# A change to a kernel

A Trainium2 kernel in raw Bass. Each change is traced through the code before it is run; then its result is given, and at the end why.

## The inputs

From the reference program:

~~~python
D_MODEL = 2048
BATCH = 1
SEQ = 256
DEPTH = 1
HEAD_DIM = 128
A_HEADS = 12
DILATED_PATTERNS = ((128, 1), (512, 4), (2048, 16))
B_HEADS = 8
M_HEADS = 4
M_HEAD_DIM = 256
MEM_LEN = 256
A_WIDTH = A_HEADS * HEAD_DIM
B_WIDTH = B_HEADS * HEAD_DIM
M_WIDTH = M_HEADS * M_HEAD_DIM
N_BRANCH = 3
BLK = 128
REL_BUCKETS = 32
REL_MAX_DIST = 2048
EPS = 1e-6
IN_WIDTHS = (A_WIDTH, A_WIDTH, A_WIDTH, A_WIDTH,
             B_WIDTH, B_WIDTH, B_WIDTH, B_WIDTH, B_HEADS,
             M_WIDTH, M_WIDTH, N_BRANCH * D_MODEL)
IN_COLS = 4 * A_WIDTH + 4 * B_WIDTH + B_HEADS + 2 * M_WIDTH + N_BRANCH * D_MODEL
kernel_name = "hybrid_gated_dilated_fox_memory_block"
_drawn_inputs = setup_inputs
def setup_inputs(seed: int = 0) -> dict:
    key = jax.random.key(seed)
    ks = jax.random.split(key, 20)
    f32 = jnp.float32
    def gain(k, shape):
        return 1.0 + 0.02 * jax.random.normal(k, shape, f32)
    return {
        "x": jax.random.normal(ks[0], (BATCH, SEQ, D_MODEL), f32),
        "mem": jax.random.normal(ks[1], (BATCH, MEM_LEN, D_MODEL), f32),
        "norm_g": gain(ks[2], (DEPTH, D_MODEL)),
        "mem_norm_g": gain(ks[3], (DEPTH, D_MODEL)),
        "w_in": jax.random.normal(ks[4], (DEPTH, D_MODEL, IN_COLS), f32) * D_MODEL ** -0.5,
        "b_forget": jnp.linspace(2.0, 6.0, B_HEADS, dtype=f32)[None]
                    + 0.1 * jax.random.normal(ks[5], (DEPTH, B_HEADS), f32),
        "b_gate": 0.02 * jax.random.normal(ks[6], (DEPTH, N_BRANCH, D_MODEL), f32),
        "rel_bias": 0.1 * jax.random.normal(ks[7], (REL_BUCKETS, A_HEADS), f32),
        "q_norm_a": gain(ks[8], (DEPTH, HEAD_DIM)),
        "k_norm_a": gain(ks[9], (DEPTH, HEAD_DIM)),
        "q_norm_b": gain(ks[10], (DEPTH, HEAD_DIM)),
        "k_norm_b": gain(ks[11], (DEPTH, HEAD_DIM)),
        "q_norm_m": gain(ks[12], (DEPTH, M_HEAD_DIM)),
        "k_norm_m": gain(ks[13], (DEPTH, M_HEAD_DIM)),
        "w_mem_kv": jax.random.normal(ks[14], (DEPTH, D_MODEL, 2 * M_WIDTH), f32) * D_MODEL ** -0.5,
        "w_proj_a": jax.random.normal(ks[15], (DEPTH, A_WIDTH, D_MODEL), f32) * A_WIDTH ** -0.5,
        "w_proj_b": jax.random.normal(ks[16], (DEPTH, B_WIDTH, D_MODEL), f32) * B_WIDTH ** -0.5,
        "w_proj_m": jax.random.normal(ks[17], (DEPTH, M_WIDTH, D_MODEL), f32) * M_WIDTH ** -0.5,
        "w_out": jax.random.normal(ks[18], (DEPTH, D_MODEL, D_MODEL), f32) * D_MODEL ** -0.5,
    }
def setup_inputs(seed=0):
    import zlib
    import numpy as np
    out = dict(_drawn_inputs(seed))
    spreads = {}
    factors = {'norm_g': 8.0,
     'mem_norm_g': 8.0,
     'b_gate': 8.0,
     'rel_bias': 8.0,
     'q_norm_a': 8.0,
     'k_norm_a': 8.0,
     'q_norm_b': 8.0,
     'k_norm_b': 8.0,
     'q_norm_m': 8.0,
     'k_norm_m': 8.0}
    for name, (base, spread) in spreads.items():
        noise = np.random.default_rng([zlib.crc32(name.encode()), seed]).standard_normal(out[name].shape)
        drawn = base * np.exp(spread * noise) if base else spread * noise
        out[name] = __import__('jax').numpy.asarray(drawn.astype(out[name].dtype))
    for name, factor in factors.items():
        out[name] = (out[name] * factor).astype(out[name].dtype)
    return out
~~~

## The kernel

This version passes the check below. Parts that the changes do not touch are left out, as marked.

~~~python
import math
import numpy as np
import concourse.bass as bass
from concourse import mybir
from concourse.alu_op_type import AluOpType as ALU
F32 = mybir.dt.float32
F32R = mybir.dt.float32r
ACT = mybir.ActivationFunctionType
AX = mybir.AxisListType
P = 128
D = 2048
S = 256
TT = S // P
KT = D // P
CW = 512
A_HEADS, B_HEADS, M_HEADS, HD, MD = 12, 8, 4, 128, 256
AW, BW, MW = A_HEADS * HD, B_HEADS * HD, M_HEADS * MD
A0 = 0
B0 = 4 * AW
F0 = B0 + 4 * BW
M0 = F0 + B_HEADS
G0 = M0 + 2 * MW
NCOLS = G0 + 3 * D
EPS = 1e-6
MASKED = 1e30
LK = 4
UK = 2
RING = 4
CU = KT // UK
BODY_U = 4 * CU
PROJ_K = (MW // P, AW // P, BW // P)
MERGE_U = 3 * CU + sum(PROJ_K) // UK
M_GROUPS = MW // CW
A_GROUPS = AW // CW
B_GROUPS = BW // CW
AB_GROUPS = A_GROUPS + B_GROUPS
GROUPS = M_GROUPS + AB_GROUPS
NCH = D // CW
OZ_M, OZ_A, OZ_B = 0, PROJ_K[0], PROJ_K[0] + PROJ_K[1]
SEG = 3 * P
S_SCORES = (0, 1)
S_PROBT = (9, 10)
S_PV = 14
S_QT, S_KT = 15, 23
S_OZT = 20
U_Z = (2, 3)
U_LOGITS = (3, 5)
U_PROBS = (4, 6)
U_COPY = (12, 13)
U_OZ = (17, 18)
U_SQ = (10, 18)
U_NORM = (13, 21)
U_EVAC = (18, 26)
U_SPLIT = (23, 24)
U_V = (27, 28)
def last_use(slot, n):
    return max(x for x in range(n) if x % RING == slot)
def x_evac(s):
    return {0: (0,), 1: (1, 2), 2: (3, 4), 3: (5, 6), 4: (7,)}.get(s, ())
def hybrid_block(nc, x, mem, norm_g, mem_norm_g, w_in, b_forget, b_gate, rel_bias,
                 q_norm_a, k_norm_a, q_norm_b, k_norm_b, q_norm_m, k_norm_m,
                 w_mem_kv, w_proj_a, w_proj_b, w_proj_m, w_out, consts, onehot, out):
    def sb(name, shape, dt=F32):
        return nc.alloc_sbuf_tensor(name, shape, dt)
    hT = [sb("hT_hi", [P, KT, S], F32R), sb("hT_lo", [P, KT, S], F32R)]
    mT = [sb("mT_hi", [P, KT, S], F32R), sb("mT_lo", [P, KT, S], F32R)]
    ozT = [sb("ozT_hi", [P, sum(PROJ_K), S], F32R), sb("ozT_lo", [P, sum(PROJ_K), S], F32R)]
    raw = sb("w_raw", [P, RING, LK, CW])
    whi = sb("w_hi", [P, RING, UK, CW], F32R)
    wlo = sb("w_lo", [P, RING, UK, CW], F32R)
    group = sb("group", [P, 8 * 1024])
    def part(at, n):
        return group[:, at:at + n]
    qT = part(0, 1024).rearrange("p (b s) -> p b s", b=4)
    kT = part(1024, 1024).rearrange("p (b s) -> p b s", b=4)
# ... lines 76 to 81 left out
    mem_sb = part(0, 2 * D).rearrange("p (t c) -> p t c", t=TT)
# ... lines 83 to 91 left out
    ident = cst[:, 0:P]
# ... lines 93 to 106 left out
    half = sb("half", [P, 8])
    gx = sb("gx", [P, KT])
# ... lines 109 to 118 left out
    inv = sb("inv", [P, 8])
    spare = sb("spare", [P, 2])
    rden = sb("rden", [P, 8])
    rel_dram = nc.dram_tensor("rel_by_distance", (A_HEADS, SEG), F32, kind="Internal").ap()
    crow_dram = nc.dram_tensor("forget_sums", (B_HEADS, S), F32, kind="Internal").ap()
    bias_dram = nc.dram_tensor("bias_tiles", (AB_GROUPS, P, 4, SEG), F32, kind="Internal").ap()
    acc = [[nc.alloc_psum_tensor(f"acc{c}{t}", [P, CW], F32) for t in range(TT)] for c in range(2)]
    side = [nc.alloc_psum_tensor(f"side{i}", [P, CW], F32) for i in range(4)]
    x_banks = side + acc[1] + side[0:2]
    sem = nc.alloc_semaphore
    load_in = [sem(f"load_in{i}") for i in range(RING)]
    x_in = [sem(f"x_in{i}") for i in range(TT)]
    gx_in, mem_in = sem("gx_in"), sem("mem_in")
    ident_in, cst_in = sem("ident_in"), sem("cst_in")
    small_in, wf_in = sem("small_in"), sem("wf_in")
    hi_done, lo_done, unit_used = sem("hi_done"), sem("lo_done"), sem("unit_used")
    chunk_taken = sem("chunk_taken")
    scores_done, logits_done, probs_done = sem("scores_done"), sem("logits_done"), sem("probs_done")
    probT_done, probT_copied, pv_done = sem("probT_done"), sem("probT_copied"), sem("pv_done")
    inv_done, rden_done, oz_done = sem("inv_done"), sem("rden_done"), sem("oz_done")
    ozT_done, oz_hi, oz_lo = sem("ozT_done"), sem("oz_hi"), sem("oz_lo")
    squares, sums, means, roots = sem("squares"), sem("sums"), sem("means"), sem("roots")
    qkT_done, qkT_evac = sem("qkT_done"), sem("qkT_evac")
    z_tanh, gains_set = sem("z_tanh"), sem("gains_set")
    bias_in, bias_out = sem("bias_in"), sem("bias_out")
    gb_in, gate_tanh = sem("gb_in"), sem("gate_tanh")
    mixed, mergedT_done, m_hi, m_lo = sem("mixed"), sem("mergedT_done"), sem("m_hi"), sem("m_lo")
    res_in, out_sem = sem("res_in"), sem("out_sem")
    pre = {n: sem("pre_" + n) for n in (
# ... lines 148 to 150 left out
    def at(n, k):
        return n + k
    x_v = x.rearrange("b (t p) d -> (b t) p d", p=P)
    mem_v = mem.rearrange("b (t p) d -> (b t) p d", p=P)
# ... lines 155 to 162 left out
    def body_chunks(kind, b):
        if kind == "m":
            return [(w_in_v[:, :, M0:], b * CW), (w_kv_v, b * CW), (w_kv_v[:, :, MW:], b * CW),
                    (w_in_v[:, :, M0 + MW:], b * CW)]
        if kind == "a":
            return [(w_in_v[:, :, A0 + i * AW:], b * CW) for i in range(4)]
        return [(w_in_v[:, :, B0 + i * BW - A_GROUPS * CW:], b * CW) for i in range(4)]
    block = nc.Block()
    with block as block:
        @block.sync
        def _(sp):
            sp.dma_start(ident, consts[:, 0:P]).then_inc(ident_in, 16)
            for t in range(TT):
                sp.dma_start(raw[:, 2 + t].rearrange("p k c -> p (k c)"), x_v[t]).then_inc(x_in[t], 16)
            def load(view, col, k, slot):
                sp.dma_start(raw[:, slot], view[:, k:k + LK, bass.ds(col, CW)]).then_inc(load_in[slot], 16)
            def loads(chunks, u0, before):
                i = 0
                for view, col, tiles in chunks:
                    for k in range(0, tiles, LK):
                        slot = i % RING
                        if i >= RING:
                            sp.wait_ge(lo_done, at(u0, 2 * (i - RING) + 2))
                        elif before is not None:
                            sp.wait_ge(lo_done, at(u0, 2 * (last_use(slot, before) - before) + 2))
                        elif slot >= 2:
                            sp.wait_ge(pre["xT"], 8)
                            sp.wait_ge(pre["sumx"], slot - 1)
                        load(view, col, k, slot)
                        if before is None and i in (1, 3):
                            sp.dma_start(mem_sb[:, i // 2], mem_v[i // 2]).then_inc(mem_in, 16)
                        if before is None and i == 3:
                            sp.dma_start(cst[:, P:], consts[:, P:]).then_inc(cst_in, 16)
                        i += 1
            def body(kind, b, u0, before):
                loads([(w, c, KT) for w, c in body_chunks(kind, b)], u0, before)
            for b in range(M_GROUPS):
                body("m", b, b * BODY_U, None if b == 0 else 2 * CU)
            ab0 = M_GROUPS * BODY_U
            body("a", 0, ab0, 2 * CU)
            with sp.Fori(1, A_GROUPS) as b:
                body("a", b, ab0 + b * BODY_U, 2 * CU)
            with sp.Fori(A_GROUPS, AB_GROUPS) as b:
                body("b", b, ab0 + b * BODY_U, 2 * CU)
            def merge(n, first, u0, before):
                c = (n - first) * CW
                views = [(w_in_v[:, :, G0 + i * D:], KT) for i in (2, 0, 1)]
                views += [(w_pm, PROJ_K[0]), (w_pa, PROJ_K[1]), (w_pb, PROJ_K[2])]
                loads([(w[:, :, first * CW:], c, tiles) for w, tiles in views], u0, before)
            m0 = GROUPS * BODY_U
            merge(0, 0, m0, 2 * CU)
            with sp.Fori(1, NCH) as n:
                merge(n, 1, m0 + n * MERGE_U, MERGE_U // 2)
            loads([(w_o, n * CW, KT) for n in range(NCH)], m0 + NCH * MERGE_U, MERGE_U // 2)
        @block.gpsimd
        def _(pool):
            pool.memset(half[:], -0.5).then_inc(pre["half"], 1)
            pool.wait_ge(pre["half"], 1)
            pool.memset(rel[32:33, :], 1.0).then_inc(pre["rel"], 1)
            pool.wait_ge(pre["rel"], 1)
            pool.wait_ge(pre["meanx"], 1)
            pool.tensor_tensor(rsx[:, 0:2], msx[:, 0:2], half[:, 0:2], ALU.pow).then_inc(pre["rootx"], 1)
            for i in range(2 * M_GROUPS):
                pool.wait_ge(means, i + 1)
                pool.tensor_tensor(rs[:, 0:4], ms[:, 0:4], half[:, 0:4], ALU.pow).then_inc(roots, 1)
                if i == 0:
                    pool.wait_ge(pre["meanm"], 1)
                    pool.wait_ge(pre["rootx"], 1)
                    pool.tensor_tensor(rsx[:, 2:4], msx[:, 2:4], half[:, 0:2], ALU.pow).then_inc(pre["rootm"], 1)
            with pool.Fori(2 * M_GROUPS, 2 * GROUPS) as i:
                pool.wait_ge(means, i + 1)
                pool.tensor_tensor(rs[:], ms[:], half[:], ALU.pow).then_inc(roots, 1)
        @block.scalar
        def _(act):
            def hi(u0, s, lc, before=BODY_U):
                ld = s // 2
                slot = ld % RING
                act.wait_ge(load_in[slot], at(16 * lc[slot], 16 * (ld // RING + 1)))
                if s >= RING:
                    act.wait_ge(unit_used, at(u0, s - RING + 1))
                elif not (isinstance(u0, int) and u0 == 0):
                    act.wait_ge(unit_used, at(u0, last_use(s, before) - before + 1))
                act.activation(whi[:, s % RING], raw[:, slot, UK * (s % 2):UK * (s % 2) + UK], ACT.Copy)\
                   .then_inc(hi_done, 1)
            act.dma_start(gx[:], norm_g.rearrange("l (p k) -> (l p) k", k=KT)).then_inc(gx_in, 16)
            act.dma_start(gm[:], mem_norm_g.rearrange("l (p k) -> (l p) k", k=KT)).then_inc(gx_in, 16)
            with nc.allow_non_contiguous_dma(reason="vectors of a few hundred words, once"):
                for i, (g, w) in enumerate(((q_norm_a, 1), (k_norm_a, 1), (q_norm_b, 1), (k_norm_b, 1),
                                            (q_norm_m, 2), (k_norm_m, 2))):
                    col = i if w == 1 else 4 + 2 * (i - 4)
                    act.dma_start(gains[:, col:col + w], g.rearrange("l (h p) -> p (l h)", p=P))\
                       .then_inc(small_in, 16)
            act.dma_start(rel[0:32, :], rel_bias).then_inc(small_in, 16)
            act.dma_start(oh[:], onehot).then_inc(small_in, 16)
            act.dma_start(bf[:], b_forget.to_broadcast([P, B_HEADS])).then_inc(small_in, 16)
            act.wait_ge(gx_in, 32)
            act.activation(spare[:, 0:1], gx[:, 0:1], ACT.Tanh)
            def tokens_hi(j):
                act.wait_ge(pre["xT"], j + 1)
                for i in range(2):
                    k = 2 * j + i
                    o = act.activation(hT[0][:, k], x_banks[j][:, i * S:(i + 1) * S], ACT.Copy, scale=gx[:, k:k + 1])
                o.then_inc(pre["x_hi"], 1)
            def beside_first(s):
                if s in (12, 13):
                    t = s - 12
                    if t:
                        act.wait_ge(pre["summ"], t)
                    act.activation(waste, mem_sb[:, t], ACT.Square, accum_out=ssx[:, 2 + t:3 + t])\
                       .then_inc(pre["summ"], 1)
                if s == 1:
                    with nc.allow_non_contiguous_dma(reason="eight columns, once"):
                        act.dma_start(wf[:], w_in_v[:, :, F0:F0 + B_HEADS]).then_inc(wf_in, 16)
                for r in range(2):
                    for j in range(4):
                        if s == 7 + 3 * r + j // 2:
                            act.wait_ge(pre["mTp"], 4 * r + j + 1)
                            for i in range(2):
                                k = 8 * r + 2 * j + i
                                o = act.activation(mT[0][:, k], side[j][:, i * S:(i + 1) * S], ACT.Copy,
                                                   scale=gm[:, k:k + 1])
                            o.then_inc(pre["mT_hi"], 1)
                if s == 9:
                    act.wait_ge(wf_in, 16)
                    act.activation(wf_hi, wf[:], ACT.Copy).then_inc(pre["wf_hi"], 1)
                if s == 17:
                    act.wait_ge(pre["vneg"], 1)
                    act.activation(ls[3][:], ls[2][:], ACT.Exp).then_inc(pre["e"], 1)
                if s == 15:
                    act.wait_ge(pre["dvec"], 1)
                    act.activation(dvec, side[2][0:A_HEADS, 0:SEG], ACT.Copy).then_inc(pre["dvec_sb"], 1)
                    act.wait_ge(pre["dvec_sb"], 1)
                    act.dma_start(rel_dram, dvec).then_inc(pre["dvec_out"], 16)
                if s == 19:
                    act.wait_ge(pre["u"], 1)
                    act.activation(ls[5][:], ls[4][:], ACT.Ln).then_inc(pre["ln"], 1)
                if s == 18:
                    act.wait_ge(pre["dvec_out"], 16)
                    for g in range(A_GROUPS):
                        for c0, n, d0 in ((0, 2 * P, 0), (P, P, 2 * P)):
                            src = bass.AP(rel_dram.tensor, g * 4 * SEG + P - 1 + c0, [[SEG, 4], [-1, P], [1, n]])
                            act.dma_start(bias_dram[g, :, :, d0:d0 + n].rearrange("p h c -> h p c"), src)\
                               .then_inc(bias_out, 16)
                if s == 25:
                    act.wait_ge(pre["crow_sb"], 1)
                    act.dma_start(crow_dram, cT).then_inc(pre["crow_out"], 16)
                if s == 27:
                    act.wait_ge(pre["crow_out"], 16)
                    for i in range(B_GROUPS):
                        act.dma_start((bias, probs)[i][:, :, 0:S], crow_dram[4 * i:4 * i + 4].rearrange("(o h) c -> o h c", o=1)
                                      .to_broadcast([P, 4, S])).then_inc(pre["crow_in"], 16)
                if s == 31:
                    for i in range(B_GROUPS):
                        act.wait_ge(pre["fbias"], 2 * i + 2)
                        act.dma_start(bias_dram[A_GROUPS + i], (bias, probs)[i]).then_inc(bias_out, 16)
            def square(kind, w, c, norm, t):
                act.wait_ge(unit_used, CU * c + CU)
                if isinstance(norm, int) and norm == 1:
                    act.wait_ge(pre["rootm"], 1)
                if isinstance(norm, int) and norm == 0:
                    act.wait_ge(pre["rootx"], 1)
                else:
                    act.wait_ge(qkT_done, at(2 * norm, 0))
                r = t + (TT if kind == "m" and w else 0)
                act.activation(qn[:, t], acc[w][t][:], ACT.Square, scale=rsx[:, r:r + 1]).then_inc(squares, 1)
            def z_post(g, t):
                act.wait_ge(unit_used, BODY_U * g + BODY_U)
                if isinstance(g, int) and g == 0:
                    act.wait_ge(pre["halfx"], 1)
                else:
                    act.wait_ge(ozT_done, at(2 * g, 0))
                act.activation(silz[:, t], acc[1][t][:], ACT.Tanh, scale=hrx[:, t:t + 1]).then_inc(z_tanh, 1)
            def evac(kind, norm, which, bank, g):
                dst = (qT, kT)[which]
# ... lines 337 to 352 left out
            def exps(kind, a, step):
# ... lines 354 to 363 left out
                else:
                    for h in (2 * step, 2 * step + 1):
                        for i, c0, n in ((2 * h, 0, 2 * P), (2 * h + 1, 2 * P, P)):
                            o = act.activation(probs[:, h, c0:c0 + n], probs[:, h, c0:c0 + n], ACT.Exp,
                                               bias=rmin[:, i:i + 1], scale=-1.0, accum_out=den[:, i:i + 1])
                o.then_inc(probs_done, 1)
            def split_oz(k0, a, bank):
                act.wait_ge(ozT_done, at(2 * a, bank + 1))
                act.wait_ge(pre["fb"], 1)
                act.activation(ozT[0][:, bass.ds(k0 + 2 * bank, 2)], side[bank][:], ACT.Copy).then_inc(oz_hi, 1)
            def attention(kind, a, k0, s):
                if s in U_PROBS:
                    exps(kind, a, U_PROBS.index(s))
                if s in U_SPLIT:
                    split_oz(k0, a, U_SPLIT.index(s))
            def body(kind, g, b, lc, attn):
                u0 = g * BODY_U
                for s in range(BODY_U):
                    if attn is None:
                        for j in x_evac(s):
                            tokens_hi(j)
                    hi(u0, s, lc)
                    if attn is None:
                        beside_first(s)
                    else:
                        if s in U_Z:
                            z_post(attn[1], U_Z.index(s))
                        attention(*attn, s)
                    for w in range(2):
                        for t in range(TT):
                            if s == U_SQ[w] + t:
                                square(kind, w, 4 * g + w, 2 * g + w, t)
                            if s == U_EVAC[w] + t:
                                evac(kind, 2 * g + w, w, t, g)
                    if attn is not None and kind == "ab" and s == 11:
                        if not (isinstance(b, int) and b == 0):
                            act.wait_ge(logits_done, at(2 * g, 0))
                            act.dma_start(bias, bias_dram[bass.ds(b, 1)].rearrange("g p h c -> (g p) h c"))\
                               .then_inc(bias_in, 16)
                        else:
                            act.wait_ge(bias_out, 16 * (2 * A_GROUPS + B_GROUPS))
                            act.dma_start(bias, bias_dram[0]).then_inc(bias_in, 16)
# ... lines 406 to 415 left out
            def merged_split(n, bank):
                act.wait_ge(mergedT_done, at(2 * n, bank + 1))
                act.wait_ge(unit_used, M_GROUPS * BODY_U)
                act.activation(mT[0][:, bass.ds(4 * n + 2 * bank, 2)], side[bank][:], ACT.Copy).then_inc(m_hi, 1)
            def merge(n, attn):
                lc = [base[s] + n * merge_l[s] for s in range(RING)]
                for s in range(MERGE_U):
# ... lines 423 to 429 left out
                    if s == 7:
# ... lines 431 to 435 left out
                        else:
                            act.wait_ge(chunk_taken, 2 * (4 * GROUPS + 6 * n))
                            for i, src in enumerate((2, 0, 1)):
                                act.dma_start(gate_b[:, i], b_gate[0, src:src + 1, bass.ds(n * CW, CW)]
                                              .to_broadcast([P, CW])).then_inc(gb_in, 16)
                    for i in range(3):
                        for t in range(TT):
# ... lines 443 to 452 left out
            for n in range(NCH):
                act.dma_start(res[n], x_c[:, :, n * CW:(n + 1) * CW]).then_inc(res_in, 16)
            for s in range(NCH * CU):
                hi(u0, s, lc, MERGE_U)
                if s in (4, 5):
                    merged_split(NCH - 1, s - 4)
                if s >= CU and s % CU == 5:
                    n = s // CU - 1
                    act.wait_ge(chunk_taken, 2 * (4 * GROUPS + 6 * NCH + n + 1))
                    act.dma_start(out_v[:, :, n * CW:(n + 1) * CW], res[n]).then_inc(out_sem, 16)
            for t in range(TT):
                act.wait_ge(chunk_taken, 2 * (4 * GROUPS + 6 * NCH + NCH - 1) + t + 1)
                act.dma_start(out_v[:, t, (NCH - 1) * CW:], res[NCH - 1][:, t]).then_inc(out_sem, 16)
            act.wait_ge(out_sem, 16 * (NCH + 1))
        @block.vector
        def _(dve):
            def lo(u0, s):
                dve.wait_ge(hi_done, at(u0, s + 1))
                dve.tensor_tensor(wlo[:, s % RING], raw[:, (s // 2) % RING, UK * (s % 2):UK * (s % 2) + UK],
                                  whi[:, s % RING].bitcast(F32), ALU.subtract).then_inc(lo_done, 1)
            def chain(name, n, ins):
                ins.then_inc(pre[name], 1)
                dve.wait_ge(pre[name], n)
            for t in range(TT):
                dve.wait_ge(x_in[t], 16)
                if t:
                    dve.wait_ge(pre["sumx"], t)
                xr = raw[:, 2 + t].rearrange("p k c -> p (k c)")
                dve.tensor_tensor_reduce(out=waste, in0=xr, in1=xr, scale=1.0, scalar=0.0, op0=ALU.mult,
                                         op1=ALU.add, accum_out=ssx[:, t:t + 1]).then_inc(pre["sumx"], 1)
            dve.wait_ge(gx_in, 32)
            def tokens_lo(j):
                dve.wait_ge(pre["x_hi"], j + 1)
                for i in range(2):
                    k = 2 * j + i
                    o = dve.scalar_tensor_tensor(hT[1][:, k], x_banks[j][:, i * S:(i + 1) * S], gx[:, k:k + 1],
                                                 hT[0][:, k].bitcast(F32), ALU.mult, ALU.subtract)
                o.then_inc(pre["x_lo"], 1)
            def norm_sums(g, norm, kind):
                heads, dim = (4, HD) if kind == "ab" else (2, MD)
                dve.wait_ge(squares, at(2 * norm, 2))
                dve.reduce_sum(ss[:, 0:2 * heads], qn.rearrange("p t (h d) -> p (t h) d", d=dim), AX.X)\
                   .then_inc(sums, 1)
                dve.wait_ge(sums, at(norm, 1))
                dve.tensor_scalar(ms[:, 0:2 * heads], ss[:, 0:2 * heads], 1.0 / dim, EPS, ALU.mult, ALU.add)\
                   .then_inc(means, 1)
            def normalise(kind, norm, w, t):
                heads, dim = (4, HD) if kind == "ab" else (2, MD)
                dve.wait_ge(roots, at(norm, 1))
                if isinstance(norm, int) and norm == 1:
                    dve.wait_ge(pre["rootm"], 1)
                r = rs[:, t * heads:(t + 1) * heads].rearrange("p (h o) -> p h o", o=1).to_broadcast([P, heads, dim])
                x = t + (TT if kind == "m" and w else 0)
                dve.scalar_tensor_tensor(qn[:, t].rearrange("p (h d) -> p h d", d=dim),
                                         acc[w][t][:].rearrange("p (h d) -> p h d", d=dim), rsx[:, x:x + 1], r,
                                         ALU.mult, ALU.mult).then_inc(chunk_taken, 1)
            def silu(g, t):
                dve.wait_ge(z_tanh, at(2 * g, t + 1))
                dve.scalar_tensor_tensor(silz[:, t], silz[:, t], 1.0, acc[1][t][:], ALU.add, ALU.mult)\
                   .then_inc(chunk_taken, 1)
# ... lines 513 to 527 left out
            def copy_probT(kind, a, step):
                dve.wait_ge(probT_done, at(2 * a, step + 1))
                if kind == "m":
                    o = dve.tensor_copy(probs_m[:, step].rearrange("p t c -> p (t c)"), side[step][:])
                else:
                    for h in (2 * step, 2 * step + 1):
                        o = dve.tensor_copy(probs[:, h], side[h][:, 0:SEG])
                o.then_inc(probT_copied, 1)
            def half_inverse(kind, a):
                n = 8 if kind == "ab" else 4
                dve.wait_ge(probs_done, at(2 * a, 2))
                dve.reciprocal(inv[:, 0:n], den[:, 0:n]).then_inc(inv_done, 1)
                dve.wait_ge(inv_done, at(a, 1))
                for t in range(TT):
                    first = t if kind == "m" else 1 - t
                    o = dve.tensor_scalar(rden[:, first:n:2], inv[:, first:n:2], hrx[:, t:t + 1], None, ALU.mult)
                o.then_inc(rden_done, 1)
# ... lines 545 to 561 left out
            def split_oz(k0, a, bank):
                dve.wait_ge(oz_hi, at(2 * a, bank + 1))
                dve.tensor_tensor(ozT[1][:, bass.ds(k0 + 2 * bank, 2)], side[bank][:].rearrange("p (k s) -> p k s", k=2),
                                  ozT[0][:, bass.ds(k0 + 2 * bank, 2)].bitcast(F32), ALU.subtract).then_inc(oz_lo, 1)
            def attention(kind, a, k0, s):
                if s in U_LOGITS:
                    logits(kind, a, U_LOGITS.index(s))
                if s in U_COPY:
                    copy_probT(kind, a, U_COPY.index(s))
                if s == U_COPY[1] + 1:
                    half_inverse(kind, a)
                if s in U_OZ:
                    gate_output(kind, a, U_OZ.index(s))
                if s in U_SPLIT:
                    split_oz(k0, a, U_SPLIT.index(s))
# ... lines 577 to 589 left out
            def beside_first(s):
# ... lines 591 to 605 left out
                if s == 8:
                    dve.wait_ge(pre["rootx"], 1)
                    dve.tensor_scalar(hrx[:], rsx[:, 0:2], 0.5, None, ALU.mult).then_inc(pre["halfx"], 1)
                if s == 9:
                    dve.wait_ge(pre["wf_hi"], 1)
                    dve.tensor_tensor(wf_lo, wf[:], wf_hi.bitcast(F32), ALU.subtract).then_inc(pre["wf_lo"], 1)
                for r in range(2):
                    for j in range(4):
                        if s == 7 + 3 * r + j // 2:
                            dve.wait_ge(pre["mT_hi"], 4 * r + j + 1)
                            for i in range(2):
                                k = 8 * r + 2 * j + i
                                o = dve.scalar_tensor_tensor(mT[1][:, k], side[j][:, i * S:(i + 1) * S],
                                                             gm[:, k:k + 1], mT[0][:, k].bitcast(F32),
                                                             ALU.mult, ALU.subtract)
                            o.then_inc(pre["mT_lo"], 1)
                if s == 14:
                    dve.wait_ge(pre["fbT"], 1)
# ... lines 624 to 649 left out
                    dve.tensor_copy(cT, side[1][0:B_HEADS, 0:S]).then_inc(pre["crow_sb"], 1)
                if s in (29, 30):
                    dve.wait_ge(pre["crow_in"], 16 * B_GROUPS)
                    dve.wait_ge(pre["ccol_sb"], 1)
                    dve.wait_ge(cst_in, 16)
                    forget_bias(s - 29)
            def body(kind, g, attn, b=None):
                u0 = g * BODY_U
                for s in range(BODY_U):
                    if attn is None:
                        for j in x_evac(s):
                            tokens_lo(j)
                    lo(u0, s)
                    if s == 9 and kind == "ab":
                        dve.wait_ge(qkT_evac, at(4 * g, 0))
                        dve.wait_ge(pre["gains"], 1)
                        dve.tensor_copy(gcur[:, 0:1], gq[:, bass.ds(b, 1)])
                        dve.tensor_copy(gcur[:, 1:2], gk[:, bass.ds(b, 1)]).then_inc(gains_set, 1)
                    if attn is None:
                        beside_first(s)
                    else:
                        for t in range(TT):
                            if s == U_Z[t] + 1:
                                silu(attn[1], t)
                        attention(*attn, s)
                    for w in range(2):
                        if s == U_SQ[w] + 1:
                            norm_sums(g, 2 * g + w, kind)
                        for t in range(TT):
                            if s == U_NORM[w] + t:
                                normalise(kind, 2 * g + w, w, t)
                    if s in U_V:
                        t = U_V.index(s)
                        dve.wait_ge(unit_used, at(u0, 3 * CU))
                        if attn is not None:
                            dve.wait_ge(pv_done, at(2 * g, 0))
                        else:
                            dve.wait_ge(pre["summ"], TT)
                        r = t + (TT if kind == "m" else 0)
                        dve.tensor_scalar(v_sb[:, t], acc[0][t][:], rsx[:, r:r + 1], None, ALU.mult)\
                           .then_inc(chunk_taken, 1)
            body("m", 0, None)
            body("m", 1, ("m", 0, OZ_M))
            body("ab", 2, ("m", 1, OZ_M + 4), 0)
            with dve.Fori(1, AB_GROUPS) as b:
                body("ab", b + M_GROUPS, ("ab", b + M_GROUPS - 1, OZ_A + 4 * (b - 1)), b)
            m0 = GROUPS * BODY_U
            c0 = 4 * GROUPS
            def mix_last(n, t, c):
                dve.wait_ge(unit_used, m0 + n * MERGE_U + MERGE_U)
                dve.wait_ge(gate_tanh, at(6 * n, 6))
                dve.wait_ge(mixed, at(4 * n, 2))
                dve.scalar_tensor_tensor(product[:, t], gates[2][:, t], 1.0, acc[1][t][:], ALU.add, ALU.mult)\
                   .then_inc(chunk_taken, 1)
                dve.wait_ge(chunk_taken, at(2 * c, t + 1))
                dve.tensor_tensor(merged[:, t], merged[:, t], product[:, t], ALU.add).then_inc(mixed, 1)
            def merged_split(n, bank):
                dve.wait_ge(m_hi, at(2 * n, bank + 1))
                dve.tensor_tensor(mT[1][:, bass.ds(4 * n + 2 * bank, 2)], side[bank][:].rearrange("p (k s) -> p k s", k=2),
                                  mT[0][:, bass.ds(4 * n + 2 * bank, 2)].bitcast(F32), ALU.subtract).then_inc(m_lo, 1)
            def merge(n, attn):
                u0, c = m0 + n * MERGE_U, c0 + 6 * n
                for s in range(MERGE_U):
# ... lines 713 to 723 left out
                    for i in range(3):
                        for t in range(TT):
                            if s == 8 * i + 10 + t:
                                dve.wait_ge(unit_used, at(u0, (i + 1) * CU))
                                dve.wait_ge(gb_in, at(48 * n, 48))
                                if attn:
# ... lines 730 to 733 left out
                    if s in (30, 31):
                        t = s - 30
                        dve.wait_ge(unit_used, at(u0, 3 * CU + PROJ_K[0] // UK))
                        dve.wait_ge(gate_tanh, at(6 * n, 2))
                        if attn:
# ... lines 739 to 741 left out
                        dve.scalar_tensor_tensor(merged[:, t], gates[0][:, t], 1.0, acc[1][t][:],
                                                 ALU.add, ALU.mult).then_inc(chunk_taken, 1)
                    if s in (36, 37):
                        t = s - 36
                        dve.wait_ge(unit_used, at(u0, MERGE_U - PROJ_K[2] // UK))
                        dve.wait_ge(gate_tanh, at(6 * n, 4))
                        dve.scalar_tensor_tensor(product[:, t], gates[1][:, t], 1.0, acc[0][t][:],
                                                 ALU.add, ALU.mult).then_inc(chunk_taken, 1)
                        dve.wait_ge(chunk_taken, at(2 * c, 9 + t))
                        dve.tensor_tensor(merged[:, t], merged[:, t], product[:, t], ALU.add).then_inc(mixed, 1)
# ... lines 752 to 756 left out
            def result(n, t):
                dve.wait_ge(unit_used, u0 + (n + 1) * CU)
                dve.wait_ge(res_in, 16 * NCH)
                dve.scalar_tensor_tensor(res[n][:, t], acc[n % 2][t][:], 0.5, res[n][:, t], ALU.mult, ALU.add)\
                   .then_inc(chunk_taken, 1)
            for s in range(NCH * CU):
                lo(u0, s)
                if s < TT:
                    mix_last(NCH - 1, s, c - 1)
                if s in (4, 5):
                    merged_split(NCH - 1, s - 4)
                if s >= CU and s % CU in (2, 3):
                    result(s // CU - 1, s % CU - 2)
            for t in range(TT):
                result(NCH - 1, t)
        @block.tensor
        def _(pe):
            def unit(u0, s, x_pair, k, banks, first, last):
                pe.wait_ge(lo_done, at(u0, s + 1))
                for j in range(UK):
                    for t in range(TT):
                        tok = slice(t * P, (t + 1) * P)
                        hi, lo = x_pair[0][:, k + j, tok], x_pair[1][:, k + j, tok]
                        pe.matmul(banks[t][:], hi, whi[:, s % RING, j], start=first and j == 0, stop=False)
                        pe.matmul(banks[t][:], hi, wlo[:, s % RING, j], start=False, stop=False)
                        o = pe.matmul(banks[t][:], lo, whi[:, s % RING, j], start=False, stop=last and j == UK - 1)
                o.then_inc(unit_used, 1)
            def chunk_free(c):
                pe.wait_ge(chunk_taken, at(2 * c, -2))
            def transposes(banks, src, done):
                for blk in range(4):
                    for t in range(TT):
                        c0 = (blk % 2) * S + t * P
                        o = pe.transpose(banks[blk // 2][:, c0:c0 + P], src[:, t, blk * P:(blk + 1) * P], ident)
                    if blk % 2:
                        o.then_inc(done, 1)
# ... lines 793 to 808 left out
            def probT(kind, a, step):
                pe.wait_ge(probs_done, at(2 * a, step + 1))
                if kind == "m":
                    for t in range(TT):
                        for k in range(TT):
                            c0 = (2 * t + k) * P
                            o = pe.transpose(side[step][:, c0:c0 + P], probs_m[:, step, t, k * P:(k + 1) * P], ident)
                else:
                    for h in (2 * step, 2 * step + 1):
                        for c0 in range(0, SEG, P):
                            o = pe.transpose(side[h][:, c0:c0 + P], probs[:, h, c0:c0 + P], ident)
                o.then_inc(probT_done, 1)
# ... lines 821 to 840 left out
            def attention(kind, a, k0, s):
                for step in range(2):
                    if s == S_SCORES[step]:
                        scores(kind, a, step)
                    if s == S_PROBT[step]:
                        probT(kind, a, step)
                if s == S_PV:
                    pv(kind, a, 0)
                    pv(kind, a, 1)
                if s == S_OZT:
                    pe.wait_ge(oz_done, at(2 * a, 2))
                    transposes(side[0:2], silz, ozT_done)
            def tokens_T(t, js):
                xk = raw[:, 2 + t].rearrange("p q c -> p (q c)").rearrange("p (i k) -> p k i", k=KT)
                for j in js:
                    if j >= 6 and t == 0:
                        pe.wait_ge(pre["x_lo"], j - 5)
                    for i in range(2):
                        c0 = i * S + t * P
                        o = pe.transpose(x_banks[j][:, c0:c0 + P], xk[:, 2 * j + i], ident)
                    if t == TT - 1:
                        o.then_inc(pre["xT"], 1)
            pe.wait_ge(ident_in, 16)
            for t in range(TT):
                pe.wait_ge(x_in[t], 16)
                tokens_T(t, range(6))
            def beside_first(s):
                if s == 1:
                    for t in range(TT):
                        tokens_T(t, range(6, 8))
                if s in (6, 9):
                    r = (6, 9).index(s)
                    pe.wait_ge(mem_in, 16 * TT)
                    pe.wait_ge(*((pre["mT_lo"], 4) if r else (pre["x_lo"], 8)))
                    for k in range(8 * r, 8 * r + 8):
                        bank = side[(k % 8) // 2]
                        for t in range(TT):
                            mk = mem_sb[:, t].rearrange("p (i k) -> p k i", k=KT)
                            c0 = (k % 2) * S + t * P
                            o = pe.transpose(bank[:, c0:c0 + P], mk[:, k], ident)
                        if k % 2:
                            o.then_inc(pre["mTp"], 1)
                if s == 12:
                    pe.wait_ge(pre["mT_lo"], 8)
                    pe.wait_ge(pre["wf_lo"], 1)
                    for k in range(KT):
                        dst = side[0][0:B_HEADS, 0:S]
                        pe.matmul(dst, wf_hi[:, k], hT[0][:, k], start=k == 0, stop=False)
                        pe.matmul(dst, wf_hi[:, k], hT[1][:, k], start=False, stop=False)
                        o = pe.matmul(dst, wf_lo[:, k], hT[0][:, k], start=False, stop=k == KT - 1)
                    o.then_inc(pre["fbT"], 1)
                if s == 13:
                    pe.wait_ge(small_in, 16 * 9)
                    pe.wait_ge(pre["rel"], 1)
                    pe.matmul(side[2][0:A_HEADS, 0:SEG], rel[:], oh[:], start=True, stop=True)\
                      .then_inc(pre["dvec"], 1)
                if s == 15:
                    pe.wait_ge(pre["fbT_sb"], 1)
                    for t in range(TT):
                        o = pe.transpose(side[1][:, t * B_HEADS:(t + 1) * B_HEADS], fbT[:, t * P:(t + 1) * P],
                                         ident[0:B_HEADS, 0:B_HEADS])
                    o.then_inc(pre["fb"], 1)
                    pe.wait_ge(pre["dvec_sb"], 1)
                if s == 22:
                    pe.wait_ge(cst_in, 16)
                    pe.wait_ge(pre["lf"], 1)
                    pe.matmul(side[0][:, 0:B_HEADS], tri[:, 0:P], ls[7][:, 0], start=True, stop=True)
                    pe.matmul(side[0][:, B_HEADS:2 * B_HEADS], tri[:, P:S], ls[7][:, 0], start=True, stop=False)
                    pe.matmul(side[0][:, B_HEADS:2 * B_HEADS], tri[:, 0:P], ls[7][:, 1], start=False, stop=True)
                    pe.matmul(side[1][0:B_HEADS, 0:S], ls[7][:, 0], tri, start=True, stop=False)
                    pe.matmul(side[1][0:B_HEADS, P:S], ls[7][:, 1], tri[:, 0:P], start=False, stop=True)\
                      .then_inc(pre["ccol"], 1)
            def body(kind, g, attn):
                u0 = g * BODY_U
                for s in range(BODY_U):
                    w = s // CU
                    if attn is None:
                        beside_first(s)
                    else:
                        attention(*attn, s)
                    for i in range(2):
                        if s == (S_QT, S_KT)[i]:
                            pe.wait_ge(chunk_taken, at(8 * g, 2 * i + 2))
                            if attn is not None:
                                pe.wait_ge(probT_copied, at(2 * g, 0))
                            if i or attn is not None:
                                pe.wait_ge(qkT_evac, at(4 * g, 2 * i))
                            transposes(side[2:4], qn, qkT_done)
                    if s % CU == 0 and (attn is not None or w >= 2):
                        chunk_free(4 * g + w)
                    if attn is None and s < CU:
                        pe.wait_ge(pre["x_lo"], s + 1)
                    x_pair = hT
                    if kind == "m" and w in (1, 2):
                        x_pair = mT
                        if attn is None and s == CU:
                            pe.wait_ge(pre["mT_lo"], 4)
                        if attn is None and s == CU + CU // 2:
                            pe.wait_ge(pre["mT_lo"], 8)
                    unit(u0, s, x_pair, UK * (s % CU), acc[w % 2], s % CU == 0, s % CU == CU - 1)
            body("m", 0, None)
            body("m", 1, ("m", 0, OZ_M))
# ... lines 943 to 976 left out
_INS = ["x", "mem", "norm_g", "mem_norm_g", "w_in", "b_forget", "b_gate", "rel_bias", "q_norm_a", "k_norm_a",
# ... lines 978 to 995 left out
def kernel(**inputs):
# ... lines 997 to 1004 left out
    for name, value in named:
        a = _np.ascontiguousarray(value)
        arrays[f"in_{name}_dram"] = a
        args.append(nc.dram_tensor(f"in_{name}_dram", a.shape, _mybir.dt.from_np(a.dtype), kind="ExternalInput").ap())
    out = nc.dram_tensor("out_dram", (1, S, D), F32, kind="ExternalOutput").ap()
# ... lines 1010 to 1013 left out
~~~

## The check

Each version is built for the chip and then run in the instruction-level simulator with its race detector on. The run must end, and the outputs must be finite and agree with the reference within bounds. A version can fail by a data race, a semaphore race, a deadlock, NaN or inf, wrong values, a read of memory that it has not written, or a refusal by the build. The simulator fills memory that was never written with NaN and refuses most reads of bytes that still belong to an earlier tile.

## Change 1, to the kernel above

~~~diff
--- before.py
+++ after.py
@@ -56,7 +56,7 @@
 def last_use(slot, n):
     return max(x for x in range(n) if x % RING == slot)
 def x_evac(s):
-    return {0: (0,), 1: (1, 2), 2: (3, 4), 3: (5, 6), 4: (7,)}.get(s, ())
+    return {0: (0, 1), 1: (2,), 2: (3, 4), 3: (5,), 4: (6,), 5: (7,)}.get(s, ())
 def hybrid_block(nc, x, mem, norm_g, mem_norm_g, w_in, b_forget, b_gate, rel_bias,
                  q_norm_a, k_norm_a, q_norm_b, k_norm_b, q_norm_m, k_norm_m,
                  w_mem_kv, w_proj_a, w_proj_b, w_proj_m, w_out, consts, onehot, out):
@@ -128,6 +128,7 @@
     sem = nc.alloc_semaphore
     load_in = [sem(f"load_in{i}") for i in range(RING)]
     x_in = [sem(f"x_in{i}") for i in range(TT)]
+    first_half_in = sem("first_half_in")
     gx_in, mem_in = sem("gx_in"), sem("mem_in")
     ident_in, cst_in = sem("ident_in"), sem("cst_in")
     small_in, wf_in = sem("small_in"), sem("wf_in")
@@ -172,8 +173,6 @@
         @block.sync
         def _(sp):
             sp.dma_start(ident, consts[:, 0:P]).then_inc(ident_in, 16)
-            for t in range(TT):
-                sp.dma_start(raw[:, 2 + t].rearrange("p k c -> p (k c)"), x_v[t]).then_inc(x_in[t], 16)
             def load(view, col, k, slot):
                 sp.dma_start(raw[:, slot], view[:, k:k + LK, bass.ds(col, CW)]).then_inc(load_in[slot], 16)
             def loads(chunks, u0, before):
@@ -188,9 +187,18 @@
                         elif slot >= 2:
                             sp.wait_ge(pre["xT"], 8)
                             sp.wait_ge(pre["sumx"], slot - 1)
-                        load(view, col, k, slot)
-                        if before is None and i in (1, 3):
-                            sp.dma_start(mem_sb[:, i // 2], mem_v[i // 2]).then_inc(mem_in, 16)
+                        if before is None and i == 0:
+                            for t in range(TT):
+                                sp.dma_start(raw[:, 2 + t].rearrange("p k c -> p (k c)"), x_v[t])\
+                                  .then_inc(x_in[t], 16)
+                                tiles_t = slice(UK * t, UK * t + UK)
+                                sp.dma_start(raw[:, slot, tiles_t], view[:, tiles_t, bass.ds(col, CW)])\
+                                  .then_inc((first_half_in, load_in[slot])[t], 16)
+                        else:
+                            load(view, col, k, slot)
+                        if before is None and i == 2:
+                            for t in range(TT):
+                                sp.dma_start(mem_sb[:, t], mem_v[t]).then_inc(mem_in, 16)
                         if before is None and i == 3:
                             sp.dma_start(cst[:, P:], consts[:, P:]).then_inc(cst_in, 16)
                         i += 1
@@ -237,7 +245,10 @@
             def hi(u0, s, lc, before=BODY_U):
                 ld = s // 2
                 slot = ld % RING
-                act.wait_ge(load_in[slot], at(16 * lc[slot], 16 * (ld // RING + 1)))
+                if isinstance(u0, int) and u0 == 0 and s == 0:
+                    act.wait_ge(first_half_in, 16)
+                else:
+                    act.wait_ge(load_in[slot], at(16 * lc[slot], 16 * (ld // RING + 1)))
                 if s >= RING:
                     act.wait_ge(unit_used, at(u0, s - RING + 1))
                 elif not (isinstance(u0, int) and u0 == 0):
@@ -255,9 +266,10 @@
             act.dma_start(rel[0:32, :], rel_bias).then_inc(small_in, 16)
             act.dma_start(oh[:], onehot).then_inc(small_in, 16)
             act.dma_start(bf[:], b_forget.to_broadcast([P, B_HEADS])).then_inc(small_in, 16)
-            act.wait_ge(gx_in, 32)
-            act.activation(spare[:, 0:1], gx[:, 0:1], ACT.Tanh)
+            act.wait_ge(pre["half"], 1)
+            act.activation(spare[:, 0:1], half[:, 0:1], ACT.Tanh)
             def tokens_hi(j):
+                act.wait_ge(gx_in, 32)
                 act.wait_ge(pre["xT"], j + 1)
                 for i in range(2):
                     k = 2 * j + i
@@ -379,10 +391,10 @@
             def body(kind, g, b, lc, attn):
                 u0 = g * BODY_U
                 for s in range(BODY_U):
+                    hi(u0, s, lc)
                     if attn is None:
                         for j in x_evac(s):
                             tokens_hi(j)
-                    hi(u0, s, lc)
                     if attn is None:
                         beside_first(s)
                     else:
@@ -473,21 +485,21 @@
             def chain(name, n, ins):
                 ins.then_inc(pre[name], 1)
                 dve.wait_ge(pre[name], n)
-            for t in range(TT):
+            def token_squares(t):
                 dve.wait_ge(x_in[t], 16)
                 if t:
                     dve.wait_ge(pre["sumx"], t)
                 xr = raw[:, 2 + t].rearrange("p k c -> p (k c)")
                 dve.tensor_tensor_reduce(out=waste, in0=xr, in1=xr, scale=1.0, scalar=0.0, op0=ALU.mult,
                                          op1=ALU.add, accum_out=ssx[:, t:t + 1]).then_inc(pre["sumx"], 1)
-            dve.wait_ge(gx_in, 32)
             def tokens_lo(j):
+                dve.wait_ge(gx_in, 32)
                 dve.wait_ge(pre["x_hi"], j + 1)
                 for i in range(2):
                     k = 2 * j + i
-                    o = dve.scalar_tensor_tensor(hT[1][:, k], x_banks[j][:, i * S:(i + 1) * S], gx[:, k:k + 1],
-                                                 hT[0][:, k].bitcast(F32), ALU.mult, ALU.subtract)
-                o.then_inc(pre["x_lo"], 1)
+                    dve.scalar_tensor_tensor(hT[1][:, k], x_banks[j][:, i * S:(i + 1) * S], gx[:, k:k + 1],
+                                             hT[0][:, k].bitcast(F32), ALU.mult, ALU.subtract)\
+                       .then_inc(pre["x_lo"], 1)
             def norm_sums(g, norm, kind):
                 heads, dim = (4, HD) if kind == "ab" else (2, MD)
                 dve.wait_ge(squares, at(2 * norm, 2))
@@ -656,10 +668,12 @@
             def body(kind, g, attn, b=None):
                 u0 = g * BODY_U
                 for s in range(BODY_U):
+                    lo(u0, s)
                     if attn is None:
                         for j in x_evac(s):
                             tokens_lo(j)
-                    lo(u0, s)
+                        if s == 3:
+                            token_squares(1)
                     if s == 9 and kind == "ab":
                         dve.wait_ge(qkT_evac, at(4 * g, 0))
                         dve.wait_ge(pre["gains"], 1)
@@ -688,6 +702,7 @@
                         r = t + (TT if kind == "m" else 0)
                         dve.tensor_scalar(v_sb[:, t], acc[0][t][:], rsx[:, r:r + 1], None, ALU.mult)\
                            .then_inc(chunk_taken, 1)
+            token_squares(0)
             body("m", 0, None)
             body("m", 1, ("m", 0, OZ_M))
             body("ab", 2, ("m", 1, OZ_M + 4), 0)
@@ -774,6 +789,8 @@
             def unit(u0, s, x_pair, k, banks, first, last):
                 pe.wait_ge(lo_done, at(u0, s + 1))
                 for j in range(UK):
+                    if isinstance(u0, int) and u0 + s < CU:
+                        pe.wait_ge(pre["x_lo"], k + j + 1)
                     for t in range(TT):
                         tok = slice(t * P, (t + 1) * P)
                         hi, lo = x_pair[0][:, k + j, tok], x_pair[1][:, k + j, tok]
@@ -854,14 +871,18 @@
                 xk = raw[:, 2 + t].rearrange("p q c -> p (q c)").rearrange("p (i k) -> p k i", k=KT)
                 for j in js:
                     if j >= 6 and t == 0:
-                        pe.wait_ge(pre["x_lo"], j - 5)
+                        pe.wait_ge(pre["x_lo"], 2 * (j - 5))
                     for i in range(2):
                         c0 = i * S + t * P
                         o = pe.transpose(x_banks[j][:, c0:c0 + P], xk[:, 2 * j + i], ident)
                     if t == TT - 1:
                         o.then_inc(pre["xT"], 1)
+            def keep_clock(n):
+                for _ in range(n):
+                    pe.transpose(acc[0][0][:, 0:P], ident, ident)
             pe.wait_ge(ident_in, 16)
             for t in range(TT):
+                keep_clock((18, 16)[t])
                 pe.wait_ge(x_in[t], 16)
                 tokens_T(t, range(6))
             def beside_first(s):
@@ -871,7 +892,7 @@
                 if s in (6, 9):
                     r = (6, 9).index(s)
                     pe.wait_ge(mem_in, 16 * TT)
-                    pe.wait_ge(*((pre["mT_lo"], 4) if r else (pre["x_lo"], 8)))
+                    pe.wait_ge(*((pre["mT_lo"], 4) if r else (pre["x_lo"], KT)))
                     for k in range(8 * r, 8 * r + 8):
                         bank = side[(k % 8) // 2]
                         for t in range(TT):
@@ -928,8 +949,6 @@
                             transposes(side[2:4], qn, qkT_done)
                     if s % CU == 0 and (attn is not None or w >= 2):
                         chunk_free(4 * g + w)
-                    if attn is None and s < CU:
-                        pe.wait_ge(pre["x_lo"], s + 1)
                     x_pair = hT
                     if kind == "m" and w in (1, 2):
                         x_pair = mT
~~~

### Trace

1. Hunks in order.
- `x_evac`: bank j is evacuated at s0 (0,1), s1 (2), s2 (3,4), s3 (5), s4 (6), s5 (7).
- New semaphore `first_half_in`.
- SP: the `x_in` loads move into `loads` at i=0. Load 0 is split into `raw[:,0,0:2]` (`first_half_in`) and `raw[:,0,2:4]` (`load_in[0]`). Both `mem_sb` loads move to after load i=2.
- ACT `hi`: step 0 of u0=0 waits on `first_half_in`.
- ACT: the Tanh reads `half` after `pre["half"]`; the `gx_in` wait moves into `tokens_hi`.
- ACT `body`: `hi` now precedes `tokens_hi`.
- DVE: the squares become `token_squares(t)`; the `gx_in` wait moves into `tokens_lo`; `pre["x_lo"]` counts per k, total 16.
- DVE `body`: `lo` precedes `tokens_lo`; `token_squares(1)` runs at s=3, `token_squares(0)` before the body.
- PE `unit`: waits `x_lo >= k+j+1` in the first chunk.
- PE `tokens_T`: waits `x_lo >= 2*(j-5)`; `keep_clock` transposes `ident` into `acc[0][0][:, 0:P]`.
- PE: the mem-transpose wait becomes `x_lo >= KT`; the old per-step `x_lo` wait is removed.

2. Load counts. `load_in[0]` still receives 16 for load 0, from the second half. `hi(0,0)` reads `raw[:,0,0:2]` after `first_half_in >= 16`. `hi(0,1)` has ld=0, slot 0, and reads `raw[:,0,2:4]` after `load_in[0] >= 16`, taking `lc[0]` as 0 for the first body (the call is left out). Load 4 reuses slot 0 after `lo_done >= 2`, which covers both halves. Each semaphore has one DMA in flight, so the counts match.

3. Does SP stall at i=2? It waits `pre["xT"] >= 8` and `pre["sumx"] >= 1`. `sumx` 1 comes from `token_squares(0)`, which needs only `x_in[0]`. `xT` 7 and 8 come from PE `beside_first(1)`, which follows `unit(0,0)`.
- `unit(0,0)` needs `lo_done >= 1` and `x_lo >= 1, 2`. ACT runs `hi(0)`, `tokens_hi(0)`, `tokens_hi(1)`, needing `xT >= 2` from the first six banks. DVE runs `lo(0)`, `tokens_lo(0)`, `tokens_lo(1)`, giving `x_lo` = 4.
- `tokens_T(0, 6..7)` waits `x_lo >= 2`, then `>= 4`. Both are met, so `xT` reaches 8 and load 2 is issued.

4. Does SP stall at i=3? It waits `sumx >= 2`, now produced at DVE s=3, after `lo(3)` and `tokens_lo(5)`. `lo(3)` needs `hi(3)`: ld=1, slot 1, loaded with no wait; s=3 < RING and u0=0, so there is no `unit_used` wait. `tokens_hi(2..5)` need only `xT >= 6`. So `sumx` reaches 2 without slot 2 or 3. Slot 3 holds x tile 1 until then, and `sp.wait_ge(pre["sumx"], slot - 1)` with slot=3 keeps the overwrite behind the read. Slot 3 is first consumed by `hi(6)`.

5. Later steps of the first chunk. `unit(s)` has k=2s and needs `x_lo >= 2s+2`, that is banks 0..s.
- After DVE step 0, 1, 2, 3, 4, 5 the count is 4, 6, 10, 12, 14, 16.
- `hi(4)` waits load 2 and `unit_used >= 1`; `hi(5)` waits `unit_used >= 2`, and `unit(1)` needs `x_lo >= 4`, available since step 0.
- `tokens_hi(7)` follows `hi(5)`; DVE gives 16 at s=5. PE s=6 waits `x_lo >= 16` and `mem_in >= 32`; mem is issued after load 2, with no further wait.
- `unit(7)` needs 16. No cycle appears.
- In the Fori bodies u0 is not an int, or `u0 + s >= 32`, so no wait is emitted, and everything is long complete.

6. Bank reuse. `x_banks[6]`, `[7]` are `side[0]`, `side[1]`. `x_lo >= 2` means both DVE reads of bank 0 are complete; those followed `x_hi >= 1`, which sits on ACT's last read. Likewise 4 for bank 1. All increments come from one strict-FIFO engine, so a value names a unique set of instructions. At s=6 `side[0..3]` are overwritten after 16. `acc[1]` (banks 4, 5) is first overwritten by `unit(8)`, behind the same wait of 16. The `hT[0]` reads in `unit` are covered through `x_lo` → `x_hi`.

7. `keep_clock`. It reads `ident` after `pe.wait_ge(ident_in, 16)` and writes fp32 into `acc[0][0]`, which is not in `x_banks`. The Trainium skill's page "PSUM — Partial Sum Buffer" states that matmuls start and complete in program order, and that a first matmul clears the written bits of the whole bank on the 32-partition quadrants it writes. `unit(0,0)` opens with `start=True` over all 512 columns and overwrites. The first reader, `square`, waits `unit_used >= 8`. The leftover identity never reaches a sum.

8. ACT warm-up and gains. `half` is written by the Pool memset that increments `pre["half"]`; ACT waits for 1. `gx` is read only after the wait in `tokens_hi`/`tokens_lo`; `gm` is read at s≥7, behind those waits on the same engines, with 32 being the full count of both DMAs.

9. `token_squares(1)` writes `waste` and `ssx[:,1]`.
- Against `token_squares(0)`: `dve.wait_ge(pre["sumx"], t)` orders them.
- Against ACT's Square into `waste` at s=12: ACT has passed `hi(6)`, waiting `load_in[3]`, issued after `sumx >= 2`. Ordered.
- Against mem: does `waste` overlap `mem_sb = part(0, 2*D)`? The mem DMAs now follow only `sumx >= 1`, so an overlap would race with `token_squares(1)`. The definition of `waste` is left out. The printed ACT line uses `waste` as output with `mem_sb[:, t]` as input for t=0 then t=1, before which an overlap with `mem_sb[:, 1]` would destroy mem data, so the printed lines point to bytes disjoint from that half.

10. Who reads `ssx[:,0:2]`? The producer of `pre["meanx"]` is not printed; DVE `beside_first` lines 591 to 605 are left out. In `body`, `token_squares(1)` at s=3 is placed before `beside_first(3)`. A reader at s≥3 with a `sumx >= 2` wait is ordered. A reader at s<3 would wait on DVE for its own later instruction and hang. The printed lines decide neither case, and show no fault.

11. `mem_in`. Two DMAs share it, and PE waits for the full 32 at s=6. ACT's mem reads at s=12 follow `pre["mTp"]` waits at s=7 onward, which follow that PE wait. The DMAs write `group` bytes 0..4095 elements per partition; `qT`/`kT` are written there only from `evac` at s=18, as before, and the loads land before PE s=6. `cst[:, P:]` is unchanged at i=3.

12. Weighing. Every printed wait was rescaled consistently to the 16-count `x_lo`, the start-up chain resolves without a cycle, and the split load keeps its counts. The riskiest new access is the late read of `raw[:,3]` by `token_squares(1)`, closed by `sp.wait_ge(pre["sumx"], slot - 1)`. The residual risks lie in unprinted lines: a `meanx` step before s=3 (deadlock), or an unprinted `x_lo` wait on the old scale (race). The forecast is a pass.

Verdict before the run: it passes the check (chance of passing: 72 in 100).

### Result

The version passed the check.

## Why change 1 passed

A near version failed with a data race:

~~~text
PsumBankConflict: PSUM bank conflict (core 0): DVE READ(side0) and the earlier Activation READ(side0) both use PSUM bank 4, partitions 0-31, and nothing orders them: the earlier instruction is Activation instruction #15 and engine DVE is only synchronized with Activation instructions through #14.
Prior Instruction I-700 : ACT Activation out=[dt.float32r@hT_hi_set+256:[[4096, 128], [1, 256]]] in=[dt.float32@side0_set+256:[[512, 128], [1, 256]], 0, dt.float32@gx_set+1:[[16, 128], [1, 1]], 0] func=ActivationFunctionType.Copy  update:S[pre_x_hi]++1
[cut]
~~~

From that version to this one:

~~~diff
--- before.py
+++ after.py
@@ -274,6 +274,6 @@
                 for i in range(2):
                     k = 2 * j + i
-                    act.activation(hT[0][:, k], x_banks[j][:, i * S:(i + 1) * S], ACT.Copy, scale=gx[:, k:k + 1])\
-                       .then_inc(pre["x_hi"], 1)
+                    o = act.activation(hT[0][:, k], x_banks[j][:, i * S:(i + 1) * S], ACT.Copy, scale=gx[:, k:k + 1])
+                o.then_inc(pre["x_hi"], 1)
             def beside_first(s):
                 if s in (12, 13):
@@ -495,7 +495,7 @@
             def tokens_lo(j):
                 dve.wait_ge(gx_in, 32)
+                dve.wait_ge(pre["x_hi"], j + 1)
                 for i in range(2):
                     k = 2 * j + i
-                    dve.wait_ge(pre["x_hi"], k + 1)
                     dve.scalar_tensor_tensor(hT[1][:, k], x_banks[j][:, i * S:(i + 1) * S], gx[:, k:k + 1],
                                              hT[0][:, k].bitcast(F32), ALU.mult, ALU.subtract)\
~~~

The fragile place is the start-up evacuation of `x_banks`, where ScalarE and VectorE both read each bank, 256 columns per instruction. The Trainium skill's page "PSUM — Partial Sum Buffer" gives the rule: two engines on one bank and quadrant collide, read against read and at disjoint columns included.

Here `o.then_inc(pre["x_hi"], 1)` sits on the second activation of bank j, and `dve.wait_ge(pre["x_hi"], j + 1)` precedes both VectorE reads, so ScalarE has left the bank first.

The near version counted per k and waited `pre["x_hi"], k + 1`. For k=0 that covers only ScalarE's read of columns 0 to 255 of `side0`; its k=1 read stays unordered. The message names it: I-700, input `side0_set+256`, scale `gx_set+1`, Activation #15, with DVE synchronized through #14. The DVE instruction is cut off; likely the k=0 read. On a chip this risks a collision (not run).

The per-k `x_lo` count is safe because TensorE overwrites a bank only after its second read: `2 * (j - 5)` gives 2 for `side[0]` and 4 for `side[1]`, and `KT` gives 16 before the mem transposes. The late `token_squares(1)` read of `raw[:, 3]` is kept ahead of load 3 by `sp.wait_ge(pre["sumx"], slot - 1)`.

The trace in hindsight. Step 6 decided it: `x_hi` "sits on ACT's last read". It was said for bank reuse; the ScalarE-read against VectorE-read collision, the near version's fault, was never posed, and step 12 ranked `raw[:,3]` riskiest instead.

Step 5 is true for the later bodies at "`u0 + s >= 32`, so no wait is emitted" but passes over the rest of the first body: there u0+s runs 8 to 31, skipped by `u0 + s < CU` with CU = 8. Counts 4, 6, 10, 12, 14, 16 recount correctly.

Steps 2 (`lc`), 9 (`waste`), 10 (`meanx`) and 11 (`evac`) rested on left-out lines. The pass settles, in the simulator, the hang, overlap and old-scale `x_lo` doubts.

To carry over. When a semaphore count around a PSUM evacuation goes from per bank to per piece, check that each other engine's first access to that bank waits for the previous engine's last access to it, reads of disjoint columns included.
